# A change to a kernel

A Trainium2 kernel in raw Bass. Each change is traced through the code before it is run; then its result is given, and at the end why.

## The inputs

From the reference program:

~~~python
D_MODEL = 1024
BATCH = 1
SEQ = 512
DEPTH = 1
CHUNK = 64
D_MIX = D_MODEL
S5_WIDTH = 512
S5_GROUP = 16
S5_GROUPS = S5_WIDTH // S5_GROUP
S5_STATE = 64
S5_DT_MIN = 1e-3
S5_DT_MAX = 1e-1
MLA_WIDTH = D_MIX - S5_WIDTH
MLA_HEADS = 8
MLA_NOPE = 64
MLA_ROPE = 32
MLA_V = MLA_WIDTH // MLA_HEADS
Q_LORA = 384
KV_LORA = 256
ROPE_THETA = 10000.0
Q_BLOCK = 128
D_IN = S5_WIDTH + Q_LORA + KV_LORA + MLA_ROPE
PEER_HEADS = 8
PEER_NKEYS = 128
PEER_EXPERTS = PEER_NKEYS * PEER_NKEYS
PEER_QDIM = 256
PEER_HALF = PEER_QDIM // 2
PEER_TOPK = 16
PEER_BLOCK = 128
DEEPNORM_ALPHA = (2.0 * DEPTH) ** 0.25
DEEPNORM_BETA = (8.0 * DEPTH) ** -0.25
NORM_EPS = 1e-6
MASK_VALUE = -1e30
kernel_name = "hybrid_s5_mla_peer_block"
~~~

The reference program's inputs, by name, type and shape:

~~~text
x: float32 [1, 512, 1024]
c: float32 [1, 1024]
positions: int32 [1, 512]
w_ada: float32 [1, 1024, 6144]
b_ada: float32 [1, 6144]
w_in: float32 [1, 1024, 1184]
s5_lambda_re: float32 [1, 32, 64]
s5_lambda_im: float32 [1, 32, 64]
s5_log_dt: float32 [1, 32]
s5_b_re: float32 [1, 32, 64, 16]
s5_b_im: float32 [1, 32, 64, 16]
s5_c_re: float32 [1, 32, 16, 64]
s5_c_im: float32 [1, 32, 16, 64]
s5_d: float32 [1, 512]
s5_w_glu: float32 [1, 512, 512]
s5_b_glu: float32 [1, 512]
mla_q_norm: float32 [1, 384]
mla_w_uq: float32 [1, 384, 768]
mla_kv_norm: float32 [1, 256]
mla_w_ukv: float32 [1, 256, 1024]
gn_s5: float32 [1, 512]
gn_mla: float32 [1, 512]
w_out: float32 [1, 1024, 1024]
ln1_g: float32 [1, 1024]
ln1_b: float32 [1, 1024]
peer_w_query: float32 [1, 1024, 2048]
peer_keys1: float32 [1, 8, 128, 128]
peer_keys2: float32 [1, 8, 128, 128]
peer_u: float32 [1, 16384, 1024]
peer_v: float32 [1, 16384, 1024]
ln2_g: float32 [1, 1024]
ln2_b: float32 [1, 1024]
~~~

## The kernel

This version passes the check below. Parts that the changes do not touch are left out, as marked.

~~~python
import numpy as np
import concourse.bass as bass
from concourse import mybir
F32 = mybir.dt.float32
F32R = mybir.dt.float32r
U32 = mybir.dt.uint32
F16 = mybir.dt.float16
BF16 = mybir.dt.bfloat16
I32 = mybir.dt.int32
ACT = mybir.ActivationFunctionType
ALU = mybir.AluOpType
AXX = mybir.AxisListType.X
P = 128
KB = 1024
T = 512
TT = T // P
D = 1024
DK = D // P
S5W, GROUPS, GH, NS = 512, 32, 16, 64
SK = S5W // P
NQ = GROUPS // 2
CH = 8
NC = T // CH
QL, KVL, ROPE, NOPE, HEADS, VD = 384, 256, 32, 64, 8, 64
QK, KK = QL // P, KVL // P
D_IN = S5W + QL + KVL + ROPE
# ... lines 27 to 30 left out
SCALE = float(NOPE + ROPE) ** -0.5
# ... lines 32 to 38 left out
ROWS = [("c", 8), ("b_ada", 48), ("s5_d", 4), ("s5_b_glu", 4), ("gn_s5", 4), ("gn_mla", 4),
        ("mla_q_norm", 3), ("mla_kv_norm", 2), ("s5_lambda_re", 16), ("s5_lambda_im", 16)]
ROW_AT, _n = {}, 0
for _name, _m in ROWS:
    ROW_AT[_name] = _n
    _n += _m
# ... lines 45 to 51 stand in the diff
        self.u_scr = nc.dram_tensor("u_scr", (S5W, T), F32).ap()
        self.mod_scr = nc.dram_tensor("mod_scr", (2, 4, 512), F32).ap()
        self.y_scr = nc.dram_tensor("y_scr", (S5W, T), F32).ap()
        self.x1_scr = nc.dram_tensor("x1_scr", (T, D), F32).ap()
        self.g_scr = nc.dram_tensor("g_scr", (P, TD // CHK, PKEYS, CHK), F32).ap()
# ... lines 57 to 60 left out
    def sb(self, name, shape, at, dtype=F32):
        return self.nc.alloc_sbuf_tensor_at(name, shape, dtype, offset=self.base + int(round(at * KB)))
    def sem(self, name):
        return self.nc.alloc_semaphore(name)
    def sems(self, names):
        return [self.sem(n) for n in names.split()]
class Steps:
# ... lines 68 to 76 left out
    def tell(self, ins, sem, n=1, by=1):
        ins.then_inc(sem, by)
        self.eng.wait_ge(sem, n)
def place(k):
    k.ident = k.sb("ident", [P, P], 0)
    k.ones = k.sb("ones", [P, P], 0.5)
    k.cols = k.sb("cols", [P, NROWS + NQ], 1)
    k.modc = k.sb("modc", [P, NMOD], 1.5)
    k.ccol = k.sb("ccol", [P, DK], 1.75)
    k.consts = k.sb("consts", [P, 4], 1.8125)
    k.eps = k.sb("eps", [P, 3], 1.84375)
# ... lines 88 to 92 left out
    k.w_ada = k.sb("w_ada", [P, 3, DK, 512], 75)
    k.uT = k.sb("uT", [P, SK, CH, NC], 123)
    k.cqT = k.sb("cqT", [P, QK, T], 131)
    k.ckvT = k.sb("ckvT", [P, KK, T], 137)
    k.krT = k.sb("krT", [P, 2, T], 141)
    k.rcos = k.sb("rcos", [P, T], 145)
    k.rsin = k.sb("rsin", [P, T], 147)
    k.kr32 = k.sb("kr32", [P, T], 149)
# ... lines 101 to 103 left out
    k.mod_acc = k.sb("mod_acc", [P, 4 * D], 6)
# ... lines 105 to 110 left out
    k.xr = k.sb("xr", [P, NQ, CH, GH], 175)
    k.xi = k.sb("xi", [P, NQ, CH, GH], 183)
    k.bb = k.sb("bb", [P, 2, NQ, GH], 191)
    k.sv = k.sb("sv", [P, 16, NQ], 193)
    k.turn_k = k.sb("turn_k", [P, TURNS, NQ], 194)
# ... lines 116 to 135 stand in the diff
    k.s_win = [k.sem(f"s_win{i}") for i in range(4)]
    k.seq_out, k.seq_evac, k.ccol_ready, k.mod_mm, k.ht_ready, k.kr_ready = k.sems("seq_out seq_evac ccol_ready mod_mm ht_ready kr_ready")
    k.z_ready, k.dt_ready, k.lrd_ready, k.mag_ready, k.rep_ready = k.sems("z_ready dt_ready lrd_ready mag_ready rep_ready")
    k.red_ready, k.sin_ready, k.rope_red, k.rope_sin = k.sems("red_ready sin_ready rope_red rope_sin")
    k.s_wuq, k.s_wukv, k.s_lncol = k.sems("s_wuq s_wukv s_lncol")
    w_ada = io["w_ada"][0].rearrange("(kt p) n -> p kt n", p=P)
    w_in = io["w_in"][0].rearrange("(kt p) n -> p kt n", p=P)
    PART = [0, 2, 1, 3] + list(range(4, 12))
    @k.block.sync
    def _(sp):
        def load_w_ada(i):
            if i >= 3:
# ... lines 148 to 155 stand in the diff
            if i < 2:
                sp.dma_start(k.w_ada[:, i, 0:4], w_ada[:, 0:4, cols]).then_inc(wa[i], 16)
                sp.dma_start(k.w_ada[:, i, 4:], w_ada[:, 4:, cols]).then_inc(wa_rest[i], 16)
            else:
                sp.dma_start(k.w_ada[:, i % 3], w_ada[:, :, cols]).then_inc(wa[i % 3], 16)
# ... lines 161 to 178 left out
        sp.wait_ge(k.dve_rows, DVE_ROWS.index(9) + 1)
        for h in range(HEADS):
            sp.dma_start(k.w_qr[:, :, h // 4, 1 - h % 2, h % 4 // 2, :], w_uq[:, :, h, NOPE:]).then_inc(k.s_wuq, 16)
        for kt in range(QK):
            sp.dma_start(k.w_qn[:, kt], w_uq[:, kt, :, 0:NOPE]).then_inc(k.s_wuq, 16)
        sp.wait_ge(k.dve_rows, DVE_ROWS.index(10) + 1)
        for kt in range(KK):
            sp.dma_start(k.w_kn[:, kt], w_ukv[:, kt, :, 0:NOPE]).then_inc(k.s_wukv, 16)
            sp.dma_start(k.w_v[:, kt], w_ukv[:, kt, :, NOPE:]).then_inc(k.s_wukv, 16)
    names = "dt lrd mag th kk rs rc sn cs den rden nr t1 t2 cr ci".split()
    sv = {n: k.sv[:, i, :] for i, n in enumerate(names)}
    sv["lre"] = k.cols[:, ROW_AT["s5_lambda_re"]:ROW_AT["s5_lambda_re"] + NQ]
# ... lines 191 to 197 stand in the diff
        act.dma_start(k.cols[:, :], io["cols"]).then_inc(k.s_cols, 16)
        act.dma_start(k.c_lay[:, :, :, :], io["s5_c"]).then_inc(k.s_crep, 16)
        act.dma_start(k.bb[:, :, :, :], io["s5_b"]).then_inc(k.s_s5in, 16)
        po = io["positions"]
# ... lines 202 to 207 left out
        nc.scalar.activation(k.ccol[:, :], k.cols[:, 0:DK], ACT.Silu).then_inc(k.ccol_ready, 1)
        nc.scalar.activation(sv["dt"], k.cols[:, NROWS:NROWS + NQ], ACT.Exp).then_inc(k.dt_ready, 1)
        act.wait_ge(k.lrd_ready, 1)
        nc.scalar.activation(sv["mag"], sv["lrd"], ACT.Exp).then_inc(k.mag_ready, 1)
        act.wait_ge(k.s_crep, 16)
        nc.scalar.activation(k.zr[:, :, 0, :], k.c_lay[:, 0], ACT.Copy)
        nc.scalar.activation(k.zn[:, :, 0, :], k.c_lay[:, 1], ACT.Copy, scale=-1.0).then_inc(k.z_ready, 1)
# ... lines 215 to 217 left out
        def evac_row(i):
            act.wait_ge(k.mod_mm, i + 1)
            if 2 <= i < 4:
                act.wait_ge(k.mod_cols, i - 1)
            dst = k.modp[:, i % 2, :] if i < 4 else k.mod_acc[:, (i - 4) * 512:(i - 3) * 512]
            nc.scalar.activation(dst, ps[:, 0, :], ACT.Copy).then_inc(k.modp_evac, 1)
# ... lines 224 to 228 left out
        act.wait_ge(k.turn_red, 1)
        nc.scalar.activation(k.turn_s[:, :, :], k.turn_s[:, :, :], ACT.Sin)
        nc.scalar.activation(k.turn_c[:, :, :], k.turn_c[:, :, :], ACT.Sin).then_inc(k.turn_ready, 1)
# ... lines 232 to 234 left out
        act.wait_ge(k.pow_done, 1)
        for dst, _, bank in FIRST:
# ... lines 237 to 239 left out
            else:
                nc.scalar.activation(k.sq[:, bank - 1 - SK], src, ACT.Square)
                ins = nc.scalar.activation(dst, src, ACT.Copy)
            ins.then_inc(k.seq_evac, 1)
        for i, (dst, _, bank) in enumerate(LATER):
            act.wait_ge(k.seq_out, 2 + i if i < 3 else 3 + i)
            if i == 0:
# ... lines 247 to 257 stand in the diff
        nc.gpsimd.memset(k.ident[:, :], 0.0).then_inc(k.s_ident, 1)
        nc.gpsimd.memset(k.negrow[:, :], 0.0).then_inc(k.s_ident, 1)
        nc.gpsimd.memset(k.ones[:, :], 1.0)
        nc.gpsimd.memset(k.onerow[:, :], 1.0)
        nc.gpsimd.memset(k.eps[:, 0:1], EPS)
        nc.gpsimd.memset(k.eps[:, 1:2], EPS / SCALE ** 2).then_inc(k.s_ident, 1)
# ... lines 264 to 268 left out
        step = k.pool_steps.on(pool)
# ... lines 270 to 273 left out
        for g in range(4):
            rows = slice(g * ROPE, (g + 1) * ROPE)
            eye = k.ident[rows, rows].unsqueeze(1)
            same = k.rep[rows, 0].rearrange("p (r c) -> p r c", c=ROPE)
            swap = k.rep[rows, 1].rearrange("p (r c) -> p r c", c=ROPE)
            nc.gpsimd.tensor_copy(same, eye.broadcast_to([ROPE, 4, ROPE]))
# ... lines 280 to 301 stand in the diff
        v = nc.vector
        tt = v.tensor_tensor
        b_ada = k.cols[:, ROW_AT["b_ada"]:ROW_AT["b_ada"] + NMOD]
        def reduce_angle(x, r_sin, r_cos, whole, done):
            step(v.tensor_scalar(whole, x, 1.0 / TWO_PI, ROUND, ALU.mult, ALU.add))
# ... lines 307 to 313 left out
        def modulation(i):
            dve.wait_ge(k.mod_cols, i + 1)
# ... lines 316 to 320 left out
        def modulate(half):
            dve.wait_ge(k.s_xt[half], 16)
            for kt in range(4 * half, 4 * half + 4):
                v.tensor_scalar(k.hT[:, kt, :], k.hT[:, kt, :], k.modc[:, DK + kt:DK + kt + 1], k.modc[:, kt:kt + 1],
                                ALU.mult, ALU.add).then_inc(k.ht_ready, 1)
# ... lines 326 to 351 left out
        for dst, x1, x2, y1, y2, op in (("cr", sv["nr"], sv["lre"], aim, sv["lim"], ALU.add),
                                        ("ci", aim, sv["lre"], sv["nr"], sv["lim"], ALU.subtract)):
# ... lines 354 to 360 left out
        for dst, m1, m2, op in ((k.xr, cr, ci, ALU.subtract), (k.xi, ci, cr, ALU.add)):
# ... lines 362 to 392 left out
        modulate(1)
        times(k.xr[:, :, 0:CH - 1], x, xi, k.pw_back, CH - 1, ALU.subtract)
        times(k.xi[:, :, 0:CH - 1], xi, x, k.pw_back, CH - 1, ALU.add)
        step.tell(tt(sv["t1"], sv["mag"], sv["mag"], ALU.mult), k.pow_done)
# ... lines 397 to 404 stand in the diff
                w, c = k.w_ada[:, i % 3, kt, :], k.ccol[:, kt:kt + 1]
                if kt == 0:
                    step(v.tensor_scalar(acc, w, c, None, ALU.mult))
                elif kt < DK - 1:
                    step(v.scalar_tensor_tensor(acc, w, c, acc, ALU.mult, ALU.add))
                else:
# ... lines 411 to 416 stand in the diff
        def warm(n):
            for _ in range(n):
                mm(ps[:, 6, 0:P], k.ident[:, :], k.ident[:, :], start=True, stop=True)
        def modulation_row(i):
            pe.wait_ge(wa[i % 3], 16 * (i // 3 + 1))
            if i >= 1:
                pe.wait_ge(k.modp_evac, i)
# ... lines 424 to 431 left out
        def modulation_columns(i):
            pe.wait_ge(k.modp_evac, i + 1)
            if i >= 1:
                pe.wait_ge(k.mod_read, i)
# ... lines 436 to 438 left out
            ins.then_inc(k.mod_cols, 1)
        def first_tiles(kt):
            pe.wait_ge(k.ht_ready, kt + 1)
            pe.wait_ge(k.s_win[kt // 2], 16)
            for _, cols, bank in FIRST:
                ins = mm(ps[:, bank, :], k.w_in[:, kt, cols], k.hT[:, kt, :], start=(kt == 0), stop=(kt == DK - 1))
            return ins
        pe.wait_ge(k.s_tab, 1)
        warm(WARM)
        pe.wait_ge(k.ccol_ready, 1)
# ... lines 449 to 457 left out
        modulation_row(2)
        first_tiles(2)
        modulation_columns(2)
        modulation_row(3)
# ... lines 462 to 474 stand in the diff
                if i == 0:
                    g = kt % 4
                    ins = mm(ps[32 * g:32 * g + 32, bank, :], k.w_in[:, kt, cols], k.hT[:, kt, :], start=(kt < 4), stop=(kt >= 4),
                             tile_position=(0, 32 * g))
# ... lines 479 to 481 left out
            if i == 2:
                pe.wait_ge(k.kr_ready, 1)
                pe.wait_ge(k.rep_ready, 1)
                pe.wait_ge(k.seq_evac, 5)
# ... lines 486 to 491 stand in the diff
    k.kt32 = k.sb("kt32", [P, NQ // 4, CH * GH], 106.5)
    k.qh = [k.sb(f"qh{i}", [P, HEADS // 2, T], at) for i, at in enumerate((46, 149))]
    k.m1 = k.sb("m1", [P, GROUPS, CH * GH], 54)
    k.ut = k.sb("ut", [P, GROUPS, NC], 70)
    k.w_qn = k.sb("w_qn", [P, QK, HEADS, NOPE], 78)
    k.w_qr = k.sb("w_qr", [P, QK, 2, 2, 2, ROPE], 84)
    k.q_raw = k.sb("q_raw", [P, 2, T], 200)
    k.w_kn = k.sb("w_kn", [P, KK, HEADS, NOPE], 90)
    k.w_v = k.sb("w_v", [P, KK, HEADS, VD], 94)
# ... lines 501 to 509 stand in the diff
    k.turn = k.sb("turn", [P, 2, NQ, NC], 175)
    k.kh = k.sb("kh", [P, HEADS, T], 6)
    k.v = k.sb("v", [P, TT, HEADS, VD], 131)
    k.bpad = k.sb("bpad", [P, 2, NQ, 2, GH], 98)
    k.ropet = k.sb("ropet", [P, T], 204)
# ... lines 515 to 520 left out
    k.rinv = k.sb("rinv", [P, TT * HEADS], 115.25)
    k.spad = k.sb("spad", [P, 2, NQ, 2, NC], 22)
NOPE_AT = (slice(0, NOPE), slice(NOPE, P))
ROPE_AT = [slice(at, at + ROPE) for at in (64, 0, 96, 32)]
MASK_AT = [slice(at, at + ROPE) for at in (96, 32, 64, 0)]
# ... lines 526 to 535 stand in the diff
    u_scr = k.u_scr
    @k.block.sync
    def _(sp):
        for sem in k.over:
            sp.sem_clear(sem)
        b_ada = io["b_ada"]
        for g in range(4):
            sp.dma_start(k.brow[32 * g:32 * g + 32, :, :],
                         bass.AP(b_ada.tensor, b_ada.offset + (4 + g) * 512, [[0, 32], [4 * 512, 2], [1, 512]])).then_inc(k.s_brow, 16)
# ... lines 545 to 551 left out
        for r in range(4):
            for qh in k.qh:
                sp.dma_start(qh[MASK_AT[r], r, :], mask[0]).then_inc(k.s_mask, 16)
        sp.wait_ge(k.modrow_ready, 1)
        sp.dma_start(k.mod_scr.rearrange("r g n -> g r n"), k.modrow[0:P:32, :, :]).then_inc(k.s_modrow, 16)
        for r in range(4):
            sp.dma_start(k.kh[MASK_AT[r], r::4, :],
                         bass.AP(mask.tensor, mask.offset + ROPE * T, [[T, ROPE], [0, 2], [1, T]])).then_inc(k.s_mask, 16)
        sp.wait_ge(k.s_modrow, 16)
        scr = k.mod_scr
        sp.dma_start(k.modc[:, 3 * DK:5 * DK], bass.AP(scr.tensor, scr.offset + D, [[1, P], [P, 2 * DK]]), allow_slow_non_contiguous=True).then_inc(k.s_modc, 16)
        sp.wait_ge(k.m1_zero, 1)
        sp.wait_ge(k.d2_evac, 1)
# ... lines 565 to 572 left out
    def _(pool):
# ... lines 574 to 582 left out
        pool.wait_ge(k.d2_out, 9)
        nc.gpsimd.memset(k.spad[:, :, :, :, :], 0.0).then_inc(k.spad_zero, 1)
    @k.block.scalar
    def _(act):
        n = 0
        def evac(pairs, n):
            act.wait_ge(k.a2_out, n + 1)
            for dst, src in pairs:
                ins = nc.scalar.activation(dst, src, ACT.Copy)
# ... lines 592 to 600 stand in the diff
                n += 1
        act.wait_ge(k.d2_out, 1)
        nc.scalar.activation(k.kt32[:, :, :].rearrange("p q n -> p (q n)"), ps[:, 4], ACT.Copy).then_inc(k.d2_evac, 1)
# ... lines 604 to 609 stand in the diff
            src = ps[:, 4 + b].rearrange("p (q two c) -> p q two c", two=2, c=NC)
            for g2 in range(2):
                half = slice(g2 * NS, (g2 + 1) * NS)
                ins = nc.scalar.activation((k.ir, k.ii)[part][half, 4 * b:4 * b + 4, 1:], src[half, :, g2, :], ACT.Copy)
            ins.then_inc(k.d2_evac, 1)
        for i in range(2):
            act.wait_ge(k.d2_out, 10 + i)
            nc.scalar.activation(k.q_raw[:, i], ps[:, 4 + 2 * i], ACT.Copy).then_inc(k.q_raw_ready, 1)
        act.wait_ge(k.mod_tail, 1)
        for i in range(4):
# ... lines 620 to 625 stand in the diff
    def _(dve):
        step = k.dve_steps.on(dve)
# ... lines 628 to 634 stand in the diff
            c, s = (a[:, i].unsqueeze(2).broadcast_to([P, NQ, n]) for a in (k.turn_c, k.turn_s))
            c0, s0, c1, s1 = tc[:, :, 0:n], ts[:, :, 0:n], tc[:, :, n:2 * n], ts[:, :, n:2 * n]
            t0, t1 = k.sct[:, 0, :, 0:n], k.sct[:, 1, :, 0:n]
            tt(c1, c0, c, ALU.mult)
            tt(t0, s0, s, ALU.mult)
# ... lines 640 to 643 left out
        dve.wait_ge(k.a2_evac, 1)
        step(v.reciprocal(k.rq[:, :], k.rq[:, :]))
        for i in range(QK):
            ins = v.scalar_tensor_tensor(k.cqn[:, i], k.cqT[:, i], qcol[:, i:i + 1], k.rq[:, :], ALU.mult, ALU.mult)
        ins.then_inc(k.cqn_ready, 1)
        dve.wait_ge(k.mod_tail, 1)
        dve.wait_ge(k.s_brow, 64)
# ... lines 651 to 669 stand in the diff
        for i in range(TURNS):
            ladder(i)
        v.tensor_copy(k.mag[:, :, 1:], k.mag8[:, :].unsqueeze(2).broadcast_to([P, NQ, NC]))
        step(v.memset(k.mag[:, :, 0:1], 0.0))
        def rope_q(i):
            dve.wait_ge(k.d2_out, 12 + i)
# ... lines 676 to 679 left out
            for r in range(4):
                rows = ROPE_AT[r]
                ins = tt(k.qh[i][rows, r], q[rows], k.ropet[rows, :], ALU.add)
            step.tell(ins, k.d2_evac, 10 + i)
        dve.wait_ge(k.d2_out, 1)
        v.memset(k.ir[:, :, 0:1], 0.0)
        v.memset(k.ii[:, :, 0:1], 0.0)
        dve.wait_ge(k.d2_evac, 9)
# ... lines 688 to 696 left out
        for part, b in enumerate((k.ir, k.ii)):
            w, m, b = (a.rearrange("p q c -> p (q c)") for a in (k.sct[:, part], k.mag[:, :, :], b[:, :, :]))
            ins = v.tensor_tensor_scan(w, m, b, 0.0, ALU.mult, ALU.add)
        step(ins)
# ... lines 701 to 711 stand in the diff
                    pe.wait_ge(k.a2_evac, n - 3)
                for q in range(4):
                    ins = nc.tensor.transpose(ps[:, n % 4, q * P:(q + 1) * P],
                                              src[:, 4 * b + q].rearrange("p s h -> p (s h)"), k.ident[:, :])
                ins.then_inc(k.a2_out, 1)
                n += 1
        for r in range(2):
            for g in range(4):
                at = (4 * r + g) * 512
                ins = mm(ps[32 * g:32 * g + 32, 6 + r, :], k.ones[:, 0:32], k.mod_acc[:, at:at + 512], start=True, stop=True,
                         tile_position=(0, 32 * g))
        ins.then_inc(k.mod_tail, 1)
# ... lines 724 to 730 left out
                             tile_position=(0, 32 * g))
        ins.then_inc(k.d2_out, 1)
        pe.wait_ge(k.cqn_ready, 1)
        pe.wait_ge(k.s_wuq, 16 * (HEADS + QK))
        for i in range(4):
            pe.wait_ge(k.a2_evac, n - 3)
            for kt in range(QK):
                ins = mm(ps[:, n % 4], k.w_qn[:, kt, 2 * i:2 * i + 2].rearrange("p h c -> p (h c)"), k.cqn[:, kt],
# ... lines 739 to 745 stand in the diff
            if j >= 4:
                pe.wait_ge(k.d2_evac, j - 2)
            elif j == 0:
                pe.wait_ge(k.d2_evac, 1)
# ... lines 750 to 754 left out
            ins.then_inc(k.d2_out, 1)
        for i in range(2):
            pe.wait_ge(k.d2_evac, 6 + 2 * i)
            for kt in range(QK):
                w = k.w_qr[:, kt, i].rearrange("p two h c -> p (two h c)")
                ins = mm(ps[:, 4 + 2 * i], w, k.cqn[:, kt], start=(kt == 0), stop=(kt == QK - 1))
            ins.then_inc(k.d2_out, 1)
        for i in range(2):
            pe.wait_ge(k.d2_evac, 7 + 2 * i)
# ... lines 764 to 770 stand in the diff
                ins = mm(ps[:, n % 4], k.w_kn[:, kt, 2 * i:2 * i + 2].rearrange("p h c -> p (h c)"), k.ckvn[:, kt],
                         start=(kt == 0), stop=(kt == KK - 1))
            ins.then_inc(k.a2_out, 1)
            n += 1
        for i in range(TT):
            pe.wait_ge(k.a2_evac, n - 3)
            for kt in range(KK):
                ins = mm(ps[:, n % 4], k.ckvn[:, kt, i * P:(i + 1) * P], k.w_v[:, kt].rearrange("p h c -> p (h c)"),
                         start=(kt == 0), stop=(kt == KK - 1))
            ins.then_inc(k.a2_out, 1)
            n += 1
        k.a2_all = n
def attend(nc, io, k, ps):
    k.sc_out, k.pt_out, k.pv_out, k.nmax_ready, k.exp_done, k.pt_evac = k.sems("sc_out pt_out pv_out nmax_ready exp_done pt_evac")
    k.o_evac, k.rinv_done, k.turned, k.spad_ready, k.s_gate = k.sems("o_evac rinv_done turned spad_ready s_gate")
    mm = nc.tensor.matmul
# ... lines 787 to 790 left out
    def _(pe):
        def scores(i):
# ... lines 793 to 796 left out
            elif i < 3:
                pe.wait_ge(k.a2_evac, k.a2_all - (3, 1, 0)[i])
            mm(ps[:, SB[i % 4], 0:n], k.qh[h // 4][:, h % 4, qb * P:n], k.kh[:, h, 0:n], start=True, stop=True).then_inc(k.sc_out, 1)
        def transposes(i):
# ... lines 801 to 804 left out
            elif i == 0:
                pe.wait_ge(k.a2_evac, k.a2_all)
# ... lines 807 to 820 left out
        pe.wait_ge(k.kr_done, 1)
        pe.wait_ge(k.d2_evac, 11)
# ... lines 823 to 830 left out
    def _(act):
# ... lines 832 to 838 left out
        def evac_probs(i):
# ... lines 840 to 844 left out
            nc.scalar.activation(k.probT[:, i % 2, 0:qb + 1].rearrange("p b n -> p (b n)"), ps[:, 3 + i % 2, 0:n],
                                 ACT.Copy).then_inc(k.pt_evac, 1)
# ... lines 847 to 861 left out
    def _(dve):
        v = nc.vector
        tt = v.tensor_tensor
        def turn_back(n):
# ... lines 866 to 878 left out
            elif n == 4:
                dve.wait_ge(k.turned, 4)
                tt(zi, zi, wi, ALU.add).then_inc(k.turned, 1)
        def evac_out(qb):
# ... lines 883 to 885 left out
            v.reciprocal(k.rinv[:, qb * HEADS:(qb + 1) * HEADS], k.rsum[:, qb * HEADS:(qb + 1) * HEADS]).then_inc(k.rinv_done, 1)
            dve.wait_ge(k.rinv_done, qb + 1)
            dve.wait_ge(k.pv_out, HEADS * (qb + 1))
            tt(k.y_mla[:, qb].rearrange("p (h c) -> p h c", c=VD), ps[:, 5 + qb % 2].rearrange("p (h c) -> p h c", c=VD),
               k.rinv[:, qb * HEADS:(qb + 1) * HEADS].unsqueeze(2).broadcast_to([P, HEADS, VD]), ALU.mult).then_inc(k.o_evac, 1)
# ... lines 891 to 934 left out
XB = [(5, 6), (7, 0), (1, 2), (3, 0)]
# ... lines 936 to 938 left out
def mix(nc, io, k, ps):
    k.s_wglu, k.s_wout, k.s_xre, k.s_ln1, k.s_yout, k.s_yin = k.sems("s_wglu s_wout s_xre s_ln1 s_yout s_yin")
    k.s_x1out, k.y_out, k.y_evac = k.sems("s_x1out y_out y_evac")
    k.ym_ready, k.ym_out, k.ym_evac, k.ssq_ready, k.mla_rt, k.d_done = k.sems("ym_ready ym_out ym_evac ssq_ready mla_rt d_done")
    k.gelu4_done, k.z_out, k.sig_done, k.y5_ready, k.sq5_ready, k.r5_out = k.sems("gelu4_done z_out sig_done y5_ready sq5_ready r5_out")
    k.r5_rt, k.y5n_ready, k.op_out, k.op_evac, k.rt1, k.ln_sq = k.sems("r5_rt y5n_ready op_out op_evac rt1 ln_sq")
    k.xn_ready, k.x1_ready, k.xt_out, k.h2_made = k.sems("xn_ready x1_ready xt_out h2_made")
    k.h_row_ready, k.s_mod2, k.h_sp = k.sems("h_row_ready s_mod2 h_sp")
    k.woa_ready, k.wob_ready, k.lncol_ready = k.sems("woa_ready wob_ready lncol_ready")
    k.h2h_done, k.h2l_done, k.wqh_done, k.wql_done = k.sems("h2h_done h2l_done wqh_done wql_done")
    k.s_keys = k.sem("s_keys")
    k.s_wq = [k.sem(f"s_wq{i}") for i in range(2)]
    mm = nc.tensor.matmul
# ... lines 952 to 954 left out
    def _(sp):
# ... lines 956 to 971 left out
        for name, dst in (("ln1_g", k.ln_g), ("ln1_b", k.ln_b)):
            a = io[name]
            sp.dma_start(dst[:, :], bass.AP(a.tensor, a.offset, [[0, P], [1, D]])).then_inc(k.s_ln1, 16)
        for dst, row in ((k.shift_row, k.mod_scr[0, 2:4]), (k.h_row, k.mod_scr[1, 0:2])):
            row = row.rearrange("g n -> (g n)")
            sp.dma_start(dst[:, :], bass.AP(row.tensor, row.offset, [[0, P], [1, D]])).then_inc(k.s_mod2, 16)
# ... lines 978 to 987 left out
    def _(pool):
        step = k.pool_steps.on(pool)
        tt = nc.gpsimd.tensor_tensor
# ... lines 991 to 993 left out
        for kt in range(SK):
# ... lines 995 to 999 left out
        def finish_x1(t):
            pool.wait_ge(k.xt_out, 2 * t + 2)
            step(tt(k.x1[:, t], k.x1[:, t], k.ln_g[:, :], ALU.mult))
            tt(k.x1[:, t], k.x1[:, t], k.ln_b[:, :], ALU.add).then_inc(k.x1_ready, 1)
# ... lines 1004 to 1010 left out
        tt(k.h_row[:, :], k.h_row[:, :], k.shift_row[:, :], ALU.add).then_inc(k.h_row_ready, 1)
# ... lines 1012 to 1016 left out
    def _(act):
# ... lines 1018 to 1024 left out
        nc.scalar.activation(k.rstd[:, :], k.ssq[:, :], ACT.Sqrt, scale=1.0 / (HEADS * VD), bias=k.eps[:, 0:1]).then_inc(k.mla_rt, 1)
        def evac_y(b):
            act.wait_ge(k.y_out, b + 1)
            nc.scalar.activation(k.yt[:, 8 * b:8 * b + 8].rearrange("p g c -> p (g c)"), ps[:, b], ACT.Copy).then_inc(k.y_evac, 1)
        evac_y(0)
        evac_y(1)
        for m in range(SK):
            act.wait_ge(k.ym_out, m + 1)
            nc.scalar.activation(k.ymT[:, m], ps[:, (6, 7, 4, 5)[m]], ACT.Copy, scale=gn[:, m:m + 1]).then_inc(k.ym_evac, 1)
# ... lines 1034 to 1038 left out
        def square(m):
            act.wait_ge(k.y5_ready, m + 1)
            nc.scalar.activation(k.sq5[:, m], k.sig[:, m], ACT.Square).then_inc(k.sq5_ready, 1)
        for m in range(SK):
            act.wait_ge(k.z_out, m + 1)
            nc.scalar.activation(k.sig[:, m], ps[:, ZB[m]], ACT.Sigmoid, bias=bglu[:, m:m + 1]).then_inc(k.sig_done, 1)
# ... lines 1045 to 1048 left out
        nc.scalar.activation(k.r5[:, :], ps[:, 4], ACT.Sqrt, scale=1.0 / S5W, bias=k.eps[:, 0:1]).then_inc(k.r5_rt, 1)
        def split_high(h):
            act.wait_ge(k.s_wq[h % 2], 16)
            nc.scalar.activation(k.w_qh[:, h % 2].rearrange(f2), k.w_q[:, h % 2].rearrange(f2), ACT.Copy).then_inc(k.wqh_done, 1)
        def make_h2(t):
            for half in range(2):
                act.wait_ge(k.xt_out, 2 * t + half + 1)
                bank = ps[:, XB[t][half]]
# ... lines 1057 to 1062 left out
                nc.scalar.activation(k.h2h[:, 4 * half:4 * half + 4, token_tile(t)], bank.rearrange("p (k n) -> p k n", k=4),
                                     ACT.Copy).then_inc(k.h2h_done, 1)
        split_high(0)
        act.wait_ge(k.lncol_ready, 1)
        for t in range(TT):
            act.wait_ge(k.rt1, t + 1)
            nc.scalar.activation(k.rstd[:, t:t + 1], k.mv[:, t, 1:2], ACT.Sqrt, bias=k.eps[:, 0:1]).then_inc(k.ln_sq, 1)
# ... lines 1070 to 1074 left out
    def _(dve):
        step = k.dve_steps.on(dve)
        v = nc.vector
        tt = v.tensor_tensor
# ... lines 1079 to 1087 left out
        for kt in range(SK):
# ... lines 1089 to 1093 left out
        tt(k.lncol[:, 1], k.lncol[:, 1], k.modc[:, 3 * DK:4 * DK], ALU.add).then_inc(k.lncol_ready, 1)
        dve.wait_ge(k.s_yin, 16)
        for m in range(SK):
            v.scalar_tensor_tensor(k.yT[:, m], k.uT[:, m], dcol[:, m:m + 1], k.yT[:, m], ALU.mult, ALU.add).then_inc(k.d_done, 1)
# ... lines 1098 to 1107 left out
        def split_low(t):
            for half in range(2):
                dve.wait_ge(k.h2h_done, 2 * t + half + 1)
                rows = slice(4 * half, 4 * half + 4)
                tt(k.h2l[:, rows, token_tile(t)], ps[:, XB[t][half]].rearrange("p (k n) -> p k n", k=4),
                   k.h2h[:, rows, token_tile(t)].bitcast(F32), ALU.subtract).then_inc(k.h2l_done, 1)
# ... lines 1114 to 1280 left out
def query(nc, io, k, ps):
    k.q_out, k.q_evac, k.iota_done, k.uth_done = k.sems("q_out q_evac iota_done uth_done")
    k.s_u = [k.sem(f"s_u{i}") for i in range(4)]
    wq = k.s_wq
    mm = nc.tensor.matmul
# ... lines 1286 to 1355 left out
    def _(act):
        def split_high(h):
            act.wait_ge(wq[h % 2], 16 * (h // 2 + 1))
            act.wait_ge(k.q_out, k.item_at["q", h // 2 - 1, 2 * (h % 2) + 1])
            nc.scalar.activation(k.w_qh[:, h % 2].rearrange("p k n -> p (k n)"), k.w_q[:, h % 2].rearrange("p k n -> p (k n)"),
                                 ACT.Copy).then_inc(k.wqh_done, 1)
        for n, (kind, g, i, b) in enumerate(k.items):
            act.wait_ge(k.q_out, n + 1)
            if kind == "q":
                dst = k.qT[:, g % 2, i]
            else:
                dst = k.s_all[:, i, 2 * g:2 * g + 2].rearrange("p a b c -> p (a b c)")
            nc.scalar.activation(dst, ps[:, b], ACT.Copy).then_inc(k.q_evac, 1)
            if kind == "q" and i % 2 == 1 and 2 * g + i // 2 + 2 < PH:
                split_high(2 * g + i // 2 + 2)
            if kind == "q" and g == PAIRS - 1 and i >= 2:
                act.wait_ge(k.s_u[i - 2], 16)
                nc.scalar.activation(k.uth[i - 2][:, :, :], k.u_raw[:, i - 2], ACT.Copy).then_inc(k.uth_done, 1)
# ... lines 1374 to 1386 left out
def experts(nc, io, k, ps, out):
    k.utl_done, k.act_out, k.gelu_done = k.sems("utl_done act_out gelu_done")
    k.w_done, k.wh_done, k.wl_done, k.vh_done, k.vl_done = k.sems("w_done wh_done wl_done vh_done vl_done")
    k.y_mm, k.y_done = k.sems("y_mm y_done")
    k.route_ready, k.rt_out, k.rt_evac, k.exp6_in, k.exp6_done = k.sems("route_ready rt_out rt_evac exp6_in exp6_done")
    k.hot_ready, k.eq_ready, k.hot1h_done, k.g_out, k.g_evac = k.sems("hot_ready eq_ready hot1h_done g_out g_evac")
    s_gate2 = k.sem("s_gate2")
    k.rows_at, k.row_used, k.gelu_sp, k.w_sp_ready = k.sems("rows_at row_used gelu_sp w_sp_ready")
    k.s_x1b, k.s_ln2, k.s_out, k.y_norm, k.y_ready = k.sems("s_x1b s_ln2 s_out y_norm y_ready")
    k.nmu2_ready, k.y_gain, k.y_last, k.y_turned = k.sems("nmu2_ready y_gain y_last y_turned")
# ... lines 1397 to 1402 left out
    mm = nc.tensor.matmul
# ... lines 1404 to 1428 left out
    def _(sp):
# ... lines 1430 to 1473 left out
        def load_vector(dst, src, sem):
            sp.dma_start(dst[:, :], bass.AP(src.tensor, src.offset, [[0, P], [1, D]])).then_inc(sem, 16)
# ... lines 1476 to 1501 left out
    def _(pool):
        tt = nc.gpsimd.tensor_tensor
# ... lines 1504 to 1524 left out
        for t in range(TT - 1):
# ... lines 1526 to 1528 left out
            tt(k.y[:, t], k.y[:, t], k.ln2_b[:, :], ALU.add).then_inc(k.y_ready, 1)
    @k.block.scalar
    def _(act):
# ... lines 1532 to 1542 left out
        def softmax_exp(it):
            act.wait_ge(k.exp6_in, it + 1)
            nc.scalar.activation(k.tops[:, it % 2], k.tops[:, it % 2], ACT.Exp).then_inc(k.exp6_done, 1)
        def evacuate_weights():
# ... lines 1547 to 1549 left out
            nc.scalar.activation(k.wT[:, :], src, ACT.Copy, scale=W_UP).then_inc(k.rt_evac, 1)
# ... lines 1551 to 1556 left out
        def evacuate_g(n):
# ... lines 1558 to 1561 left out
            nc.scalar.activation(k.stage[:, ch % 2, :, at:at + HOTS],
                                 ps[:, 4 + n % 2].rearrange("p (t e) -> p e t", t=HOTS), ACT.Copy, scale=1.0 / W_UP).then_inc(k.g_evac, 1)
# ... lines 1564 to 1600 left out
        for t in range(TT):
            act.wait_ge(k.rt1, TT + t + 1)
            nc.scalar.activation(k.rstd2[:, t:t + 1], k.mv2[:, t, 1:2], ACT.Sqrt, bias=k.eps[:, 0:1]).then_inc(k.ln_sq, 1)
            if t < TT - 1:
                act.wait_ge(k.nmu2_ready, t + 1)
                nc.scalar.activation(k.y[:, t], y_at[t], ACT.Identity, scale=k.rstd2[:, t:t + 1],
                                     bias=k.nmu2[:, t:t + 1]).then_inc(k.y_norm, 1)
# ... lines 1608 to 1677 left out
        tt = v.tensor_tensor
        step = k.dve_steps.on(dve)
# ... lines 1680 to 1848 left out
        for it, rows in ((2, (5, 5, 5, 2, 4, 4)), (3, (5, 5, 4, 2, 3, 3))):
# ... lines 1850 to 1901 left out
    ps = nc.alloc_psum_tensor("ps", [P, 8, 512], F32)
# ... lines 1903 to 1918 left out
    cols = [np.asarray(inputs[name]).reshape(-1, P).T for name, _ in ROWS]
    cols.append(np.repeat(np.asarray(inputs["s5_log_dt"]).reshape(NQ, 2).T, NS, axis=0))
    return np.ascontiguousarray(np.concatenate(cols, axis=1))
# ... lines 1922 to 1924 left out
def mask_rows():
    rows = np.zeros((2, ROPE, T), np.float32)
# ... lines 1927 to 1935 left out
def kernel(**inputs):
# ... lines 1937 to 1940 left out
    for name in _INS + ["b_ada", "rope_rows", "mask_rows", "xT", "cols", "s5_b", "s5_c", "keysT", "ln_cols"]:
# ... lines 1942 to 1957 left out
        elif name == "peer_u":
# ... lines 1959 to 1961 left out
            io["peer_uT"] = nc.dram_tensor("in_peer_uT", blocks.shape, F32, kind="ExternalInput").ap()
# ... lines 1963 to 1965 left out
        io[name] = nc.dram_tensor("in_" + name, a.shape, mybir.dt.from_np(a.dtype), kind="ExternalInput").ap()
# ... lines 1967 to 1969 left out
~~~

## The check

Each version is built for the chip and then run in the instruction-level simulator with its race detector on. The run must end, and the outputs must be finite and agree with the reference within bounds. A version can fail by a data race, a semaphore race, a deadlock, NaN or inf, wrong values, a read of memory that it has not written, or a refusal by the build. The simulator fills memory that was never written with NaN and refuses most reads of bytes that still belong to an earlier tile.

## Change 1, to the kernel above

~~~diff
--- before.py
+++ after.py
@@ -45,7 +45,7 @@
 NROWS = _n
 TURNS = 6
 WARM = 20
-PE_ROWS, POOL_ROWS, DVE_ROWS = 5, (5, 8), (6, 7, 9, 10, 11)
+PE_ROWS, DVE_ROWS = 7, (7, 8, 9, 10, 11)
 class Plan:
     def __init__(self, nc):
         self.nc = nc
@@ -116,20 +116,21 @@
     k.pw = k.sb("pw", [P, 2, NQ, CH], 204)
     k.pw_back = k.sb("pw_back", [P, 2, NQ, CH - 1], 205)
     k.wide = k.sb("wide", [P, NQ, CH, GH], 196)
-    k.mag8 = k.sb("mag8", [P, NQ], 194.625)
-    k.turn_s = k.sb("turn_s", [P, TURNS, NQ], 194.75)
-    k.turn_c = k.sb("turn_c", [P, TURNS, NQ], 195.125)
+    k.mag8 = k.sb("mag8", [P, NQ], 3)
+    k.turn_s = k.sb("turn_s", [P, TURNS, NQ], 3.25)
+    k.turn_c = k.sb("turn_c", [P, TURNS, NQ], 3.75)
     k.turn_x = k.sb("turn_x", [P, TURNS, NQ], 195.5)
     k.c_lay = k.sb("c_lay", [P, 2, NQ, GH], 131)
     k.dtmp = k.sb("dtmp", [P, 2, NQ, GH], 133)
     k.sq = k.sb("sq", [P, QK + KK, T], 196)
     k.perm = k.sb("perm", [P, P], 206)
+    k.ckvn = k.sb("ckvn", [P, KK, T], 191.25)
 def bc(ap, shape):
     return ap.broadcast_to(shape)
 def condition(nc, io, k, ps):
     k.s_cols, k.s_s5in, k.s_crep, k.s_ropein, k.s_ident, k.s_tab = k.sems("s_cols s_s5in s_crep s_ropein s_ident s_tab")
-    k.modp_evac, k.dve_rows, k.pool_rows, k.mod_tail, k.mod_cols, k.mod_read = k.sems("modp_evac dve_rows pool_rows mod_tail mod_cols mod_read")
-    k.s_brow, k.pow_done, k.turn_red, k.turn_ready = k.sems("s_brow pow_done turn_red turn_ready")
+    k.modp_evac, k.dve_rows, k.ckv_norm, k.mod_tail, k.mod_cols, k.mod_read = k.sems("modp_evac dve_rows ckv_norm mod_tail mod_cols mod_read")
+    k.s_brow, k.pow_done, k.turn_red, k.turn_ready, k.ckv_sq = k.sems("s_brow pow_done turn_red turn_ready ckv_sq")
     wa = [k.sem(f"w_ada_in{i}") for i in range(3)]
     wa_rest = [k.sem(f"w_ada_rest{i}") for i in range(2)]
     k.s_xt = [k.sem(f"s_xt{i}") for i in range(2)]
@@ -148,8 +149,6 @@
                 old = i - 3
                 if old < PE_ROWS:
                     sp.wait_ge(k.mod_mm, old + 1)
-                elif old in POOL_ROWS:
-                    sp.wait_ge(k.pool_rows, POOL_ROWS.index(old) + 1)
                 else:
                     sp.wait_ge(k.dve_rows, DVE_ROWS.index(old) + 1)
             cols = slice(PART[i] * 512, (PART[i] + 1) * 512)
@@ -191,7 +190,7 @@
     sv["lim"] = k.cols[:, ROW_AT["s5_lambda_im"]:ROW_AT["s5_lambda_im"] + NQ]
     FIRST = [(k.uT[:, m], slice(m * P, (m + 1) * P), 1 + m) for m in range(SK)]
     FIRST += [(k.cqT[:, m], slice(S5W + m * P, S5W + (m + 1) * P), 5 + m) for m in range(2)]
-    LATER = [(k.kr32[:, :], slice(D_IN - ROPE, D_IN), 7), (k.ckvT[:, 0], slice(S5W + QL, S5W + QL + P), 1),
+    LATER = [(k.kr32[:, :], slice(D_IN - ROPE, D_IN), 0), (k.ckvT[:, 0], slice(S5W + QL, S5W + QL + P), 1),
              (k.ckvT[:, 1], slice(S5W + QL + P, S5W + QL + KVL), 2), (k.cqT[:, 2], slice(S5W + 2 * P, S5W + QL), 3)]
     @k.block.scalar
     def _(act):
@@ -247,11 +246,15 @@
                 nc.scalar.activation(dst, ps[:, bank, :], ACT.Copy).then_inc(k.kr_ready, 1)
             else:
                 nc.scalar.activation(dst, ps[:, bank, :], ACT.Copy)
-                nc.scalar.activation(k.sq[:, QK + i - 1 if i < 3 else QK - 1], ps[:, bank, :], ACT.Square)
+                ins = nc.scalar.activation(k.sq[:, QK + i - 1 if i < 3 else QK - 1], ps[:, bank, :], ACT.Square)
+                if i < 3:
+                    ins.then_inc(k.ckv_sq, 1)
             if i == 2:
                 act.wait_ge(k.seq_out, 5)
                 for j in range(2):
                     nc.scalar.activation(k.krT[:, j, :], ps[:, 4 + j, :], ACT.Copy)
+                act.wait_ge(k.ckv_norm, 1)
+                nc.scalar.activation(ps[:, 6, :], ps[:, 6, :], ACT.Sqrt, scale=1.0 / KVL, bias=k.eps[:, 0:1]).then_inc(k.ckv_norm, 1)
     @k.block.gpsimd
     def _(pool):
         nc.gpsimd.memset(k.c_pad[:, :, :], 0.0).then_inc(k.s_ident, 1)
@@ -280,22 +283,6 @@
             nc.gpsimd.tensor_copy(swap[:, :, 0:hr], eye[:, :, hr:].broadcast_to([ROPE, 4, hr]))
             ins = nc.gpsimd.tensor_copy(swap[:, :, hr:], eye[:, :, 0:hr].broadcast_to([ROPE, 4, hr]))
         ins.then_inc(k.rep_ready, 1)
-        pool.wait_ge(k.rep_ready, 1)
-        pool.wait_ge(k.ccol_ready, 1)
-        for i in POOL_ROWS:
-            pool.wait_ge(wa[i % 3], 16 * (i // 3 + 1))
-            acc = k.mod_acc[:, (i - 4) * 512:(i - 3) * 512]
-            for kt in range(DK):
-                w, c = k.w_ada[:, i % 3, kt, :], k.ccol[:, kt:kt + 1]
-                if kt == 0:
-                    step(nc.gpsimd.tensor_scalar(acc, w, c, None, ALU.mult))
-                    continue
-                step(nc.gpsimd.tensor_scalar(w, w, c, None, ALU.mult))
-                ins = nc.gpsimd.tensor_tensor(acc, acc, w, ALU.add)
-                if kt < DK - 1:
-                    step(ins)
-                else:
-                    ins.then_inc(k.pool_rows, 1)
     @k.block.vector
     def _(dve):
         step = k.dve_steps.on(dve)
@@ -397,8 +384,7 @@
         step(tt(sv["t2"], sv["t1"], sv["t1"], ALU.mult))
         step(tt(k.mag8[:, :], sv["t2"], sv["t2"], ALU.mult))
         dve.wait_ge(k.ccol_ready, 1)
-        dve.wait_ge(k.modp_evac, PE_ROWS)
-        acc = ps[:, 0, :]
+        acc = ps[:, 7, :]
         for i in DVE_ROWS:
             dve.wait_ge(wa[i % 3], 16 * (i // 3 + 1))
             for kt in range(DK):
@@ -411,6 +397,11 @@
                     v.scalar_tensor_tensor(k.mod_acc[:, (i - 4) * 512:(i - 3) * 512], w, c, acc, ALU.mult,
                                            ALU.add).then_inc(k.dve_rows, 1)
             dve.wait_ge(k.dve_rows, DVE_ROWS.index(i) + 1)
+        kcol = k.cols[:, ROW_AT["mla_kv_norm"]:]
+        dve.wait_ge(k.ckv_norm, 2)
+        step(v.reciprocal(ps[:, 6, :], ps[:, 6, :]))
+        for i in range(KK):
+            v.scalar_tensor_tensor(k.ckvn[:, i], k.ckvT[:, i], kcol[:, i:i + 1], ps[:, 6, :], ALU.mult, ALU.mult)
     @k.block.tensor
     def _(pe):
         mm = nc.tensor.matmul
@@ -462,13 +453,13 @@
         first_tiles(3)
         modulation_columns(3)
         for kt in range(4, DK):
-            ins = first_tiles(kt)
             if kt < PE_ROWS:
                 modulation_row(kt)
+            ins = first_tiles(kt)
         ins.then_inc(k.seq_out, 1)
         for i, (_, cols, bank) in enumerate(LATER):
             if i == 0:
-                pe.wait_ge(k.mod_read, 4)
+                pe.wait_ge(k.modp_evac, PE_ROWS)
             else:
                 pe.wait_ge(k.seq_evac, i)
             for kt in range(DK):
@@ -486,6 +477,11 @@
                 for j in range(2):
                     ins = mm(ps[:, 4 + j, :], k.rep[:, j, :], k.kr32[:, :], start=True, stop=True)
                 ins.then_inc(k.seq_out, 1)
+                pe.wait_ge(k.seq_evac, 6)
+                pe.wait_ge(k.ckv_sq, 2)
+                for j in range(KK):
+                    ins = mm(ps[:, 6, :], k.ones[:, :], k.sq[:, QK + j], start=(j == 0), stop=(j == KK - 1))
+                ins.then_inc(k.ckv_norm, 1)
 def place_attention(k):
     k.xtr = k.sb("xtr", [P, NQ, P], 22)
     k.xti = k.sb("xti", [P, NQ, P], 30)
@@ -501,9 +497,7 @@
     k.ir = k.sb("ir", [P, NQ, NC + 1], 98)
     k.ii = k.sb("ii", [P, NQ, NC + 1], 102.125)
     k.cqn = k.sb("cqn", [P, QK, T], 109)
-    k.ckvn = k.sb("ckvn", [P, KK, T], 115)
     k.rq = k.sb("rq", [P, T], 119)
-    k.rkv = k.sb("rkv", [P, T], 121)
     k.mag = k.sb("mag", [P, NQ, NC + 1], 195.5)
     k.brow = k.sb("brow", [P, 2, 512], 38)
     k.modrow = k.sb("modrow", [P, 2, 512], 42)
@@ -526,10 +520,10 @@
 def project(nc, io, k, ps):
     k.over = k.s_xt + k.s_win + [k.turn_red, k.turn_ready, k.pow_done, k.s_cols, k.s_s5in, k.s_crep, k.s_ropein, k.dt_ready,
                                  k.lrd_ready, k.mag_ready, k.red_ready, k.sin_ready, k.rope_red, k.rope_sin, k.z_ready,
-                                 k.kr_ready, k.rep_ready, k.mod_cols, k.mod_read, k.ht_ready, k.seq_evac]
+                                 k.kr_ready, k.rep_ready, k.mod_cols, k.mod_read, k.ht_ready, k.seq_evac, k.ckv_sq, k.ckv_norm]
     k.s_mask, k.modrow_ready, k.s_modrow, k.s_modc, k.spad_zero = k.sems("s_mask modrow_ready s_modrow s_modc spad_zero")
     k.s_uout, k.s_m1, k.q_raw_ready, k.kr_done = k.sems("s_uout s_m1 q_raw_ready kr_done")
-    k.a2_out, k.a2_evac, k.d2_out, k.d2_evac, k.cqn_ready, k.ckvn_ready = k.sems("a2_out a2_evac d2_out d2_evac cqn_ready ckvn_ready")
+    k.a2_out, k.a2_evac, k.d2_out, k.d2_evac, k.cqn_ready, k.kr_sum = k.sems("a2_out a2_evac d2_out d2_evac cqn_ready kr_sum")
     k.bpad_zero, k.bpad_ready, k.m1_zero = k.sems("bpad_zero bpad_ready m1_zero")
     s_ut = k.sem("s_ut")
     mm = nc.tensor.matmul
@@ -592,9 +586,7 @@
             ins.then_inc(k.a2_evac, 1)
         act.wait_ge(k.a2_out, 1)
         nc.scalar.activation(k.rq[:, :], ps[:, 0], ACT.Sqrt, scale=1.0 / (QL * SCALE ** 2), bias=k.eps[:, 1:2]).then_inc(k.a2_evac, 1)
-        act.wait_ge(k.a2_out, 2)
-        nc.scalar.activation(k.rkv[:, :], ps[:, 1], ACT.Sqrt, scale=1.0 / KVL, bias=k.eps[:, 0:1]).then_inc(k.a2_evac, 1)
-        n = 2
+        n = 1
         for dst in (k.xtr, k.xti):
             for b in range(4):
                 evac([(dst[:, 4 * b:4 * b + 4].rearrange("p q n -> p (q n)"), ps[:, n % 4])], n)
@@ -604,6 +596,10 @@
         for i in range(4):
             evac([(k.qh[i // 2][rows, 2 * (i % 2) + odd], ps[rows, n % 4]) for odd, rows in enumerate(NOPE_AT)], n)
             n += 1
+            act.wait_ge(k.kr_sum, 1)
+            rows = ROPE_AT[i]
+            ins = nc.scalar.activation(k.kh[rows, i::4, :], k.krT[rows, 0].unsqueeze(1).broadcast_to([ROPE, 2, T]), ACT.Copy)
+        ins.then_inc(k.kr_done, 1)
         for j in range(8):
             part, b = j // 4, j % 4
             act.wait_ge(k.d2_out, 2 + j)
@@ -620,6 +616,8 @@
             evac([(k.kh[rows, 2 * i + odd], ps[rows, n % 4]) for odd, rows in enumerate(NOPE_AT)], n)
             n += 1
         for i in range(TT):
+            if i == TT - 1:
+                nc.scalar.activation(k.eps[:, 2:3], k.eps[:, 0:1], ACT.Exp)
             evac([(k.v[:, i].rearrange("p h c -> p (h c)"), ps[:, n % 4])], n)
             n += 1
     @k.block.vector
@@ -628,7 +626,6 @@
         v = nc.vector
         tt = v.tensor_tensor
         qcol = k.cols[:, ROW_AT["mla_q_norm"]:]
-        kcol = k.cols[:, ROW_AT["mla_kv_norm"]:]
         tc, ts = k.turn[:, 0], k.turn[:, 1]
         def ladder(i):
             n = 1 << i
@@ -651,19 +648,10 @@
         for r in range(2):
             ins = v.scalar_tensor_tensor(k.modrow[:, r], ps[:, 6 + r], k.consts[:, 2 + r:3 + r], k.brow[:, r], ALU.add, ALU.add)
         step.tell(ins, k.modrow_ready)
-        dve.wait_ge(k.a2_evac, 2)
-        step(v.reciprocal(k.rkv[:, :], k.rkv[:, :]))
-        for i in range(KK):
-            ins = v.scalar_tensor_tensor(k.ckvn[:, i], k.ckvT[:, i], kcol[:, i:i + 1], k.rkv[:, :], ALU.mult, ALU.mult)
-        ins.then_inc(k.ckvn_ready, 1)
         tt(k.ropet[:, :], k.krT[:, 1], k.rsin[:, :], ALU.mult)
         step(tt(k.krT[:, 0], k.krT[:, 0], k.rcos[:, :], ALU.mult))
-        for r in range(4):
-            rows = ROPE_AT[r]
-            ins = tt(k.kh[rows, r::4, :], k.krT[rows, 0].unsqueeze(1).broadcast_to([ROPE, 2, T]),
-                     k.ropet[rows, :].unsqueeze(1).broadcast_to([ROPE, 2, T]), ALU.add)
-        step.tell(ins, k.kr_done)
-        dve.wait_ge(k.a2_out, 10)
+        step.tell(tt(k.krT[:, 0], k.krT[:, 0], k.ropet[:, :], ALU.add), k.kr_sum)
+        dve.wait_ge(k.a2_out, 9)
         dve.wait_ge(k.bpad_ready, 1)
         v.memset(tc[:, :, 0:1], 1.0)
         step(v.memset(ts[:, :, 0:1], 0.0))
@@ -701,11 +689,10 @@
     @k.block.tensor
     def _(pe):
         n = 0
-        for tiles in (range(QK), range(QK, QK + KK)):
-            for i in tiles:
-                ins = mm(ps[:, n % 4], k.ones[:, :], k.sq[:, i], start=(i == tiles[0]), stop=(i == tiles[-1]))
-            ins.then_inc(k.a2_out, 1)
-            n += 1
+        for i in range(QK):
+            ins = mm(ps[:, n % 4], k.ones[:, :], k.sq[:, i], start=(i == 0), stop=(i == QK - 1))
+        ins.then_inc(k.a2_out, 1)
+        n += 1
         for src in (k.xr, k.xi):
             for b in range(4):
                 if n >= 4:
@@ -739,7 +726,7 @@
                          start=(kt == 0), stop=(kt == QK - 1))
             ins.then_inc(k.a2_out, 1)
             n += 1
-        pe.wait_ge(k.a2_evac, 10)
+        pe.wait_ge(k.a2_evac, 9)
         pe.wait_ge(s_ut, 16 * CH)
         for j in range(8):
             part, b = j // 4, j % 4
@@ -764,7 +751,6 @@
             pe.wait_ge(k.q_raw_ready, i + 1)
             mm(ps[:, 5 + 2 * i], k.perm[:, :], k.q_raw[:, i], start=True, stop=True).then_inc(k.d2_out, 1)
         pe.wait_ge(k.s_wukv, 16 * 2 * KK)
-        pe.wait_ge(k.ckvn_ready, 1)
         for i in range(4):
             pe.wait_ge(k.a2_evac, n - 3)
             for kt in range(KK):
~~~

### Trace

1. The diff in order.
   - `PE_ROWS` goes 5 to 7; the pool rows go, with `pool_rows`.
   - `mag8`, `turn_s`, `turn_c` move to 3, 3.25 and 3.75 KiB; `ckvn` moves from 115 to 191.25.
   - Semaphores `ckv_norm`, `ckv_sq`, `kr_sum` are new; `ckvn_ready` goes.
   - The `w_ada` load loses its pool wait.
   - `kr32` moves from bank 7 to bank 0, the DVE row accumulator from bank 0 to bank 7.
   - ACT, PE and DVE compute the kv norm in bank 6 inside `condition`.
   - PE swaps `modulation_row` and `first_tiles`; LATER waits `modp_evac` 7.
   - `rkv` goes; the two new semaphores join `k.over`.
   - In `project`, ACT starts at `n = 1`, writes the `kh` rope rows, and gains an Exp into `eps[:, 2:3]`; DVE makes `kr_sum`; literal waits 10 become 9; PE drops one `a2_out` tile.

2. Rows 5 and 6 on PE. For kt = 4, 5, 6 `modulation_row(kt)` runs, waiting `modp_evac` 4, 5, 6 and `wa[i % 3]`. Row 6 needs `wa[0]` at 48, whose load waits `mod_mm` 4 (old = 3). Rows 7 to 11 belong to DVE: row 8's load waits `mod_mm` 6, row 10's waits `dve_rows` 1, row 11's waits 2. Printed gates use index(9)+1 = 3 and index(10)+1 = 4, which follow the new tuple. The callers of `evac_row` are left out. Nothing printed forms a cycle.

3. Bank 0 for `kr32`. Does the LATER matmul overwrite row 6 before it is evacuated? `pe.wait_ge(k.modp_evac, PE_ROWS)` is 7, the seventh evacuation of bank 0. Then `project` reuses bank 0 for the q norm, after PE has waited `kr_ready` for the bank's copy-out. That closes it.

4. Bank 7 for the DVE accumulator. The old wait `mod_read` 4 before bank 7 suggests the column results stood there; their writer is left out. DVE itself consumes them through `mod_cols` before its `modulate(1)`, and then waits for its own `pow_done` ahead of the row loop, so the accumulator is ordered behind those reads, and PE no longer writes bank 7 in LATER.

5. Bank 6 chain. Its previous user is `cqT[:, 1]`, sixth in FIRST; PE waits `seq_evac` 6. `ckv_sq` gets +1 at i = 1 and i = 2, so 2 means sq[3] and sq[4] exist. PE raises `ckv_norm` to 1, ACT waits for 1 and raises it to 2, DVE waits for 2. `seq_out` is 4 and then 5 before this point, and ACT's waits 4 and 5 match, so there is no cycle. ACT and DVE write fp32 to PSUM, which the Trainium skill's PSUM page allows, and `scalar_tensor_tensor` takes one PSUM tensor. `ckvT` was copied on ACT ahead of the Sqrt, in a FIFO queue.

6. SBUF moves. `ckvn` is 2·512·4 = 4 KiB, 191.25 to 195.25. It covers `bb`, `sv` and `turn_k`, whose printed uses on DVE and ACT come earlier; `turn_x` and `mag` start at 195.5. `turn_s` ends at 3.625 and `turn_c` at 4.125. What else lies between 2 and 6 KiB is left out. The last `ckvn` writes signal nothing, but `sq[:, 2]` likewise crosses from `condition` to PE in `project` unsignalled, and the clears of `k.over` need the phases separated, so a phase boundary orders them.

7. `kh` rope rows on ACT. `kh` (6 to 22 KiB) covers `mod_acc`. Is `mod_acc` still being read? DVE waits `mod_tail` before raising `kr_sum`, and ACT waits `kr_sum`, so the matmuls over `mod_acc` have finished. Before this DVE needs `a2_evac` 1 from ACT and, through `mod_tail`, PE's transposes need up to `a2_evac` 5, all raised before ACT waits `kr_sum`, so no deadlock. The mask DMA waits `modrow_ready`, on disjoint rows.

8. Counts in `project`. n: q norm 0, transposes 1 to 8, q tiles 9 to 12, k tiles 13 to 16, v tiles 17 to 20. `a2_evac` 9 means all transposes were copied; `a2_out` 9 means PE's transposes have read `xr` and `xi`. Both 10-to-9 edits are right. Bank n % 4 with wait n − 3 still protects the bank inside this phase: n = 20 waits 17, the evacuation of n = 16.

9. The consumer after the phase: `attend` uses
   `pe.wait_ge(k.a2_evac, k.a2_all - (3, 1, 0)[i])` then writes `ps[:, SB[i % 4], 0:n]`. The diff leaves these offsets alone, while `k.a2_all` goes from 22 to 21. Do the offsets still name the right banks? `SB` is left out. Other printed banks in this phase are 3 and 4 (`ps[:, 3 + i % 2]`) and 5 and 6 (`ps[:, 5 + qb % 2]`), so four score banks leave 0, 1, 2, 7.
   - Before: count 19 freed n = 18, bank 2; count 21 freed n = 20, bank 0; count 22 freed n = 21, bank 1. Offsets (3, 1, 0) fit the order 2, 0, 1 exactly, then 7.
   - After: v tiles n = 17, 18, 19, 20 are in banks 1, 2, 3, 0. Count 18 frees n = 17, bank 1. Bank 2 needs count 19. Count 20 frees n = 19, bank 3. Bank 0 needs count 21.
   So score 0 would write bank 2 when only v tile 0 is certain to be copied, while ACT may still have to read v tile 1 there; score 1 would write bank 0 before v tile 3 is read.

10. Does another wait close step 9? `kr_done` is raised by ACT in the q loop, before any v copy. `d2_evac` 11 comes from DVE's second `rope_q`, which does not depend on v copies. PE's own last wait in `project` is 17. `a2_evac` at `a2_all` is waited by `transposes(0)` and by score 2, which follow. A phase boundary would make these waits pointless, so `attend` evidently runs on without one. The new Exp sits before the last v copy and widens score 1's window. The Trainium skill's PSUM page says engines sharing a bank and quadrant are not arbitrated, and a semaphore is needed.

11. Forecast. Steps 2 to 8 close on printed lines or end at omitted ones. Step 9 rests on an inferred `SB`, but the offsets fit the old rotation exactly and miss the new one by one bank. The PE score write and the ACT copy of a v tile are then unordered on one PSUM bank, which the race detector would meet before wrong values could be compared. A data race is expected.

Verdict before the run: it fails with a data race (chance of passing: 17 in 100).

### Result

The version failed with a data race.

~~~text
PsumBankConflict: PSUM bank conflict (core 0): Activation READ(ps) and the earlier PE WRITE(ps) both use PSUM bank 2, partitions 0-31, and nothing orders them: the earlier instruction is PE instruction #342 and engine Activation is only synchronized with PE instructions through #337.
Prior Instruction I-1455 :  PE Matmult wait:S[a2_evac]>=18 out=[dt.float32@ps_set+1024:[[4096, 128], [1, 128]]] in=[dt.float32@kh_116_set:[[4096, 128], [1, 128]], dt.float32@qh0_99_set:[[2048, 128], [1, 128]]] start_tensor_calc=True stop_tensor_calc=True tile_size=(128, 128) tile_position=(0, 0)  update:S[sc_out]++1
Current Instruction I-1154 : ACT Activation wait:S[a2_out]>=19 out=[dt.float32@v_117_set+512:[[2048, 128], [1, 512]]] in=[dt.float32@ps_set+1024:[[4096, 128], [1, 512]], 0, 1, 0] func=ActivationFunctionType.Copy  update:S[a2_evac]++1
~~~

## Trying a fix

Step 9 found this fault. PE #342 is score 0, writing bank 2 after `a2_evac` 18, which is 21 − 3. The ACT copy waiting `a2_out` 19 reads v tile 1 (n = 18) there. Scores 0 and 1 need counts 19 and likely 21, hence offsets (2, 0, 0).

~~~diff
--- before.py
+++ after.py
@@ -782,5 +782,5 @@
                 pe.wait_ge(k.exp_done, i - 3)
             elif i < 3:
-                pe.wait_ge(k.a2_evac, k.a2_all - (3, 1, 0)[i])
+                pe.wait_ge(k.a2_evac, k.a2_all - (2, 0, 0)[i])
             mm(ps[:, SB[i % 4], 0:n], k.qh[h // 4][:, h % 4, qb * P:n], k.kh[:, h, 0:n], start=True, stop=True).then_inc(k.sc_out, 1)
         def transposes(i):
~~~

Score 0 now waits for count 19, which includes the copy of v tile 1 out of bank 2. Scores 1 and 2 wait for all 21 copies, so any bank of the project rotation is free. Those copies need nothing from `attend`, so no cycle forms. The remaining risk is a left-out literal count or bank use that the conflict hid; the printed counts were already renumbered, so a pass is likely. Chance of passing: 86 in 100.

The patched version passed the check.

The run confirms that offset 2 orders score 0 after v tile 1; no run tested score 1's offset alone. Its bank rests on the left-out `SB`. The patch cures the fault, in a version not run on a chip. It gives up the overlap of score 1 with the last v copy and the Exp before it, and keeps all of the change.

## Why change 1 failed

A wait written as an offset from a total stands for the banks of the last tiles, so one that leaves out some of the last tiles can fail once the total changes its place in the rotation. Before the change, 22 tiles put the four v tiles in banks 2, 3, 0, 1: offset 3 took in the copy out of bank 2, and offsets 1 and 0 fit the inferred banks 0 and 1.

A run on a chip could go wrong: the Trainium skill's page "PSUM — Partial Sum Buffer" says colliding engines raise `PSUM_COLLISION` and reads can return wrong data. Score 0 could also overwrite v tile 1 before its copy.

The trace in hindsight. The forecast was right, and step 9 decided it. `SB` is left out; its order was inferred from the old offsets, and the message confirms bank 2 for score 0 only. Step 10's reading that no phase boundary separates `project` from `attend` was an inference, borne out by the report that nothing orders the two instructions. Steps 2, 4 and 6 met left-out lines or inferred a boundary; the patched version leaves those changes in place and passed, so the check objected to none of them. Step 9's second pair, score 1 on bank 0 against v tile 3, stays an inference: the patched version makes score 1 wait for 21, which frees bank 0, and no run shows whether 20 would have failed.

To carry over. When a change adds or removes a tile in a sequence that rotates through PSUM banks by a running index, recompute the bank of each last tile against every later wait written as an offset from the total.
